# A change to a kernel

A Trainium2 kernel in raw Bass. Each change is traced through the code before it is run; then its result is given, and at the end why.

## The inputs

From the reference program:

~~~python
D_MODEL = 1024
BATCH = 1
SEQ = 256
DEPTH = 2
CHUNK = 64
HEAD_DIM = 64
A_HEADS = 8
A_WIDTH = A_HEADS * HEAD_DIM
A_LEFT_CHUNKS = 8
A_BAND = (A_LEFT_CHUNKS + 1) * CHUNK
REL_CLIP = 256
POOL_WINDOWS = (2, 4, 8, 16)
POOL_GROUPS = 4
POOL_GROUP_DIM = 128
B_WIDTH = POOL_GROUPS * POOL_GROUP_DIM
C_HEADS = 4
C_QK_WIDTH = C_HEADS * 2 * HEAD_DIM
C_V_DIM = 2 * HEAD_DIM
C_WIDTH = C_HEADS * C_V_DIM
Q_BLOCK = 128
ROPE_THETA = 500000.0
ROPE_DIM = HEAD_DIM // 4
N_BRANCH = 3
IN_SIZES = [A_WIDTH] * 3 + [B_WIDTH] + [C_QK_WIDTH] * 2 + [C_WIDTH] + [D_MODEL] * N_BRANCH
D_IN = sum(IN_SIZES)
N_EXPERTS = 64
TOP_K = 8
N_GROUPS = 8
TOPK_GROUPS = 4
EXPERT_DIM = 256
ROUTED_SCALE = 2.5
DISPATCH_BLOCK = 128
DN_ALPHA = (2 * DEPTH) ** 0.25
DN_BETA = (8 * DEPTH) ** -0.25
LN_EPS = 1e-5
RMS_EPS = 1e-5
kernel_name = "hybrid_chunk_causal_moe_trunk"
_drawn_inputs = setup_inputs
def setup_inputs(seed: int = 0) -> dict:
    key = jax.random.key(seed)
    ks = jax.random.split(key, 24)
    L, D, E, F = DEPTH, D_MODEL, N_EXPERTS, EXPERT_DIM
    def nrm(k, shape, scale):
        return jax.random.normal(k, shape, jnp.float32) * scale
    return {
        "x": nrm(ks[0], (BATCH, SEQ, D), 1.0),
        "w_in": nrm(ks[1], (L, D, D_IN), D ** -0.5),
        "rel_bias": nrm(ks[2], (L, A_HEADS, 2 * REL_CLIP + 1), 0.2),
        "pool_w": nrm(ks[3], (L, POOL_GROUPS, POOL_GROUP_DIM, POOL_GROUP_DIM), POOL_GROUP_DIM ** -0.5),
        "pool_scale": 1.0 + nrm(ks[4], (L, B_WIDTH), 0.05),
        "lambda_q1": nrm(ks[5], (L, HEAD_DIM), 0.1),
        "lambda_k1": nrm(ks[6], (L, HEAD_DIM), 0.1),
        "lambda_q2": nrm(ks[7], (L, HEAD_DIM), 0.1),
        "lambda_k2": nrm(ks[8], (L, HEAD_DIM), 0.1),
        "subln_g": 1.0 + nrm(ks[9], (L, C_V_DIM), 0.05),
        "w_branch_a": nrm(ks[10], (L, A_WIDTH, D), A_WIDTH ** -0.5),
        "w_branch_b": nrm(ks[11], (L, B_WIDTH, D), B_WIDTH ** -0.5),
        "w_branch_c": nrm(ks[12], (L, C_WIDTH, D), C_WIDTH ** -0.5),
        "w_out": nrm(ks[13], (L, D, D), D ** -0.5 * DN_BETA),
        "ln1_g": 1.0 + nrm(ks[14], (L, D), 0.05),
        "ln1_b": nrm(ks[15], (L, D), 0.02),
        "router_w": nrm(ks[16], (L, D, E), D ** -0.5),
        "router_bias": nrm(ks[17], (L, E), 0.01),
        "expert_w_gate_up": nrm(ks[18], (L, E, D, 2 * F), D ** -0.5),
        "expert_w_down": nrm(ks[19], (L, E, F, D), F ** -0.5 * DN_BETA),
        "shared_w_gate_up": nrm(ks[20], (L, D, 2 * F), D ** -0.5),
        "shared_w_down": nrm(ks[21], (L, F, D), F ** -0.5 * DN_BETA),
        "ln2_g": 1.0 + nrm(ks[22], (L, D), 0.05),
        "ln2_b": nrm(ks[23], (L, D), 0.02),
    }
def setup_inputs(seed=0):
    import zlib
    import numpy as np
    out = dict(_drawn_inputs(seed))
    spreads = {}
    factors = {}
    for name, (base, spread) in spreads.items():
        noise = np.random.default_rng([zlib.crc32(name.encode()), seed]).standard_normal(out[name].shape)
        drawn = base * np.exp(spread * noise) if base else spread * noise
        out[name] = __import__('jax').numpy.asarray(drawn.astype(out[name].dtype))
    for name, factor in factors.items():
        out[name] = (out[name] * factor).astype(out[name].dtype)
    return out
~~~

## The kernel

This version passes the check below. Parts that the changes do not touch are left out, as marked.

~~~python
# ... lines 1 to 3 stand in the diff
F32 = mybir.dt.float32
F32R = mybir.dt.float32r
BF16 = mybir.dt.bfloat16
I32 = mybir.dt.int32
ALU = mybir.AluOpType
ACT = mybir.ActivationFunctionType
AX = mybir.AxisListType.X
P = 128
D = 1024
KD = D // P
S = 256
TT = S // P
L = 2
CHUNK = 64
WIDTH = 512
KW = WIDTH // P
NE = 64
PAIRS = NE // 2
FE = 256
# ... lines 23 to 28 stand in the diff
ROUTED_SCALE = 2.5
ALPHA = (2 * L) ** 0.25
LN_EPS = 1e-5
RMS_EPS = 1e-5
REL_CLIP = 256
# ... lines 34 to 36 left out
ROPE_DIM = 16
CONST = {}
CONST_COLS = 0
for _name, _width in (("ident", P), ("cos", S), ("sin", S), ("rotate", P), ("mask", S), ("iota", SLOTS),
                      ("earlier", GROUPS * GROUPS), ("ones", P), ("ramp", 4 * 16), ("rounds", ROUNDS - 1), ("token", TT), ("tokens", S), ("before", P)):
    CONST[_name] = (CONST_COLS, CONST_COLS + _width)
    CONST_COLS += _width
Z_BLOCKS = [("va", 1024), ("qa", 0), ("ka", 512), ("qc", 2048), ("kc", 2560), ("vc", 3072), ("ub", 1536),
# ... lines 45 to 52 left out
def plan():
    sc = lambda i: [("scores", i, 0), ("scores", i, 1)]
    tr = lambda i: [("turn", i, j) for j in range(2 if unit(i)[0] == 0 else 1)]
    after = {
# ... lines 57 to 72 left out
INDEX = {task: n for n, task in enumerate(PLAN)}
# ... lines 74 to 79 left out
        for n, task in enumerate(PLAN):
# ... lines 81 to 96 left out
CHUNK_AT = {c: n for n, c in enumerate(CHUNKS)}
LAST_TASK = [("z", 2 * b + h, 0) if kind == "z" else ("branch", b, 2 * h + 1) for kind, b, h in CHUNKS if kind != "out"]
AFTER_TASK = {task: n + WBUFS for n, task in enumerate(LAST_TASK) if n + WBUFS < NC}
def low_tasks():
    at = {}
    for task, n in AFTER_TASK.items():
        first = INDEX[task]
        last = first
        while last + 1 < NT and PLAN[last + 1][0] not in ("z", "branch", "xt"):
            last += 1
        inside = [PLAN[k] for k in range(first, last + 1) if PLAN[k][0] == "scores" and PLAN[k][2] == 1]
        long = [PLAN[k] for k in range(first, last + 1) if PLAN[k] == ("rms", 0, 0)]
        at[inside[0] if inside else long[0] if long else PLAN[last]] = n
    return at
LOW_AT = low_tasks()
# ... lines 112 to 117 stand in the diff
          out):
    with ExitStack() as ctx:
        def sb(name, shape, dt=F32):
            return ctx.enter_context(nc.sbuf_tensor(name, shape, dt))
        def sem(name):
            return ctx.enter_context(nc.semaphore(name))
# ... lines 124 to 130 stand in the diff
        router_sb = sb("router_sb", [P, KD, NE])
# ... lines 132 to 138 stand in the diff
        neg_max = sb("neg_max", [P, 2, 4])
        sums = sb("sums", [P, 2, 4])
        recips = sb("recips", [P, 2, 4])
# ... lines 142 to 149 left out
        count_f = sb("count_f", [P, 1])
        over = sb("over", [P, ROUNDS - 1])
        count_i = sb("count_i", [P, L], I32)
# ... lines 153 to 162 stand in the diff
        def region(name, size):
            first = (nc.sbuf_base + 31) // 32 * 32
            sb(name, [P, size // 4])
            return lambda n, offset, shape, dt=F32: nc.alloc_sbuf_tensor_at(n, shape, dt, offset=first + offset)
        KB = 1024
        place = region("weights_region", 48 * KB)
        gu_a = place("gu_a", 0, [P, 2, KD, 2 * FE])
        dn_a = place("dn_a", 32 * KB, [P, 2, KF, D])
        w_hi = [place(f"w_hi{n}", 16 * n * KB, [P, KD, S], F32R) for n in range(WBUFS)]
        w_lo = [place(f"w_lo{n}", (16 * n + 8) * KB, [P, KD, S], F32R) for n in range(WBUFS)]
        place = region("x_region", 16 * KB)
        x_hi = place("x_hi", 0, [P, KD, S], F32R)
        x_lo = place("x_lo", 8 * KB, [P, KD, S], F32R)
        x_t = place("x_t", 0, [P, KD, S])
        dn_c = place("dn_c", 0, [P, 2, KF, D])
        score = place("score", 8 * KB, [P, TT, NE])
        choice = place("choice", 8 * KB + 512, [P, TT, NE])
        replaced = place("replaced", 9 * KB, [P, TT, NE])
        sel = place("sel", 9 * KB + 512, [P, TT, NE])
        top = place("top", 10 * KB, [P, TT * GROUPS, 8])
        beats = place("beats", 10 * KB + 512, [P, TT, GROUPS, GROUPS])
        ties = place("ties", 11 * KB, [P, TT, GROUPS, GROUPS])
        sh_silu = place("sh_silu", 12 * KB, [P, KF, S])[:]
        sh_t = place("sh_t", 14 * KB, [P, KF, S])[:]
        arena_at = (nc.sbuf_base + 31) // 32 * 32
        arena = sb("arena", [P, 20480])
        def view(at, *shape, dt=F32):
            size = 1
            for n in shape:
                size *= n
            words = size if dt == F32 else size // 2
            v = arena[:, at:at + words]
            if dt != F32:
                v = v.bitcast(dt)
            if len(shape) == 2:
                v = v.rearrange("p (a b) -> p a b", a=shape[0])
            elif len(shape) == 3:
                v = v.rearrange("p (a b c) -> p a b c", a=shape[0], b=shape[1])
            return v
        gu_b = view(0, 2, KD, 2 * FE)
# ... lines 203 to 211 stand in the diff
        qc_t, kc_t, vc = view(3072, KW, S), view(4096, KW, S), view(5120, TT, WIDTH)
        ub_t = view(6144, KW, S)
        probs = [view(7168, 4, S), view(8192, 4, S)]
        probs_t = view(9216, 4, 2, P)
        yc_t, mixed, pooled = view(11264, KW, S), view(12288, KW, S), view(13312, KW, S)
        bias_rev = view(14336, 8, S)
        yb_t = view(2048, KW, S)
        sig = view(0, KD, S)
        merged = view(18432, KD, S)
        merged_hi, merged_lo = x_hi, x_lo
        squares, rms = view(7168, KW, S), view(8192, KW, S)
        lam_in = view(12288, L, 4, CHUNK)
        before_in = view(18432, 1, P)[:, 0, :]
        q_t, k_t = [qa_t, qc_t], [ka_t, kc_t]
        part_at = [(16384, 17408), (14336, 15360), (16384, 17408)]
        y_hi_of, y_lo_of = [[nc.alloc_sbuf_tensor_at(f"y{n}_{part}", [P, KW, S], F32R, offset=arena_at + 4 * at[i])
                             for n, at in zip("abc", part_at)] for i, part in enumerate(("hi", "lo"))]
# ... lines 229 to 235 stand in the diff
        ident = const("ident")
        x_in = [sem(f"x_in{t}") for t in range(TT)]
# ... lines 238 to 275 left out
        ln_done = sem("ln_done")
# ... lines 277 to 280 left out
        gates_ready = sem("gates_ready")
# ... lines 282 to 285 left out
        s_ready = sem("s_ready")
        gathered = sem("gathered")
        xe_ready = sem("xe_ready")
# ... lines 289 to 294 left out
        slots_turned = sem("slots_turned")
        gate_s_ready = sem("gate_s_ready")
        onehot_t_ready = sem("onehot_t_ready")
# ... lines 298 to 310 left out
        def wait_evac(eng, l, task):
            _, b, uses = at(l, task)
            eng.wait_ge(bank_free[b], uses + 1)
# ... lines 314 to 321 left out
        def chunk_in(n):
            kind, b, h = CHUNKS[n]
            if kind == "z":
                return ring_w[:, BLOCK_OF_Z[b] % 2, :].rearrange("p (k n) -> p k n", k=KD)[:, :, S * h:S * h + S]
            if kind == "out":
                return ring_w[:, BLOCK_OF[kind, b] % 2, :].rearrange("p (k n) -> p k n", k=KD)[:, KW * h:KW * h + KW, :]
            return ring_w[:, BLOCK_OF[kind, b] % 2, :].rearrange("p (k n) -> p k n", k=KW)[:, :, WIDTH * h:WIDTH * h + WIDTH]
        def chunk_part(buffers, n):
# ... lines 330 to 337 stand in the diff
            return more * HALVES + (HALVES - SHORT_FROM // 2)
        def short_loops(more):
# ... lines 340 to 345 stand in the diff
                                 bias=eps[:, 0:1]).then_inc(std_ready, 1)
        def load_ln(eng, l, which):
            g, b = ((ln1_g, ln1_b), (ln2_g, ln2_b))[which]
            eng.dma_start(ln_gb[:, 0, :], g[l].partition_broadcast(P)).then_inc(ln_in, 16)
            eng.dma_start(ln_gb[:, 1, :], b[l].partition_broadcast(P)).then_inc(ln_in, 16)
        def load_bias(eng, l):
            head = 2 * REL_CLIP + 1
            rows = bass.AP(tensor=rel_bias.tensor, offset=rel_bias.offset + l * 8 * head + REL_CLIP - P + 1,
                           ap=[[1, P], [head, 8], [1, S]])
            eng.dma_start(bias_rev, rows).then_inc(bias_in, 16)
        def load_params(eng, l):
            eng.dma_start(router_sb[:], router_w[l].rearrange("(p k) e -> p k e", k=KD)).then_inc(params_in, 16)
# ... lines 358 to 360 left out
        def _(sp):
# ... lines 362 to 364 left out
            def load_block(l, n):
                kind, b = BLOCKS[n]
                slot, before = n % 2, n - 2
# ... lines 368 to 395 left out
                sp.dma_start(dst, src).then_inc(block_in[slot], 16)
            def load_up(l, slot, pair, experts=(0, 2)):
# ... lines 398 to 402 left out
                sp.dma_start(gu[slot][:, a:b], expert_w_gate_up[l, bass.ds(2 * pair + a, b - a)]
                             .rearrange("e (p k) n -> p e k n", k=KD)).then_inc(gu_in[slot], 16)
            def load_down(l, slot, pair):
                sp.dma_start(dn[slot], expert_w_down[l, bass.ds(2 * pair, 2)]
                             .rearrange("e (p k) n -> p e k n", k=KF)).then_inc(dn_in[slot], 16)
# ... lines 408 to 426 left out
            for l in range(L):
                for n in range(0 if l == 0 else 2, NB - 2):
# ... lines 429 to 436 left out
                    if n == 8:
                        if l:
                            sp.wait_ge(ln_done, TT * 2 * l)
# ... lines 440 to 459 left out
                if l + 1 < L:
                    sp.wait_ge(up_done, 2 * start + SHORT_FROM - 2)
# ... lines 462 to 468 left out
            for t in range(TT):
                sp.wait_ge(ln_done, TT * (2 * L - 1) + t + 1)
# ... lines 471 to 473 left out
        def _(pool):
            for l in range(L):
                pool.wait_ge(bias_in, 16 * (l + 1))
                pool.memset(bias_rev[0:CHUNK, :, 0:CHUNK], NEG).then_inc(bias_masked, 1)
                for task in PLAN:
# ... lines 479 to 483 left out
                    W = P * (qt + 1)
# ... lines 485 to 490 left out
                    else:
                        ins.then_inc(scaled, 1)
                        pool.wait_ge(scaled, l * 4 + i - 3)
                        pool.tensor_tensor(p[:, 0::2, :], p[:, 0::2, :], p[:, 1::2, :], ALU.add).then_inc(probs_ready, 1)
        @block.scalar
        def _(act):
            def split_high(l, n):
# ... lines 498 to 503 left out
                nc.scalar.copy(chunk_part(w_hi, n), chunk_in(n)).then_inc(w_hi_ready, 1)
# ... lines 505 to 510 left out
            for l in range(L):
                for task in PLAN:
# ... lines 513 to 523 left out
                    elif kind == "xt" and j < 3:
# ... lines 525 to 528 left out
                        if j:
                            nc.scalar.copy(xg_hi[:, j - 1],
                                           x_tok[:, j - 1, :].rearrange("p (q k) -> p k q", k=KD)).then_inc(xg_hi_ready, 1)
                    elif kind == "z":
                        wait_task(act, l, task)
                        name, half = Z_BLOCKS[i // 2][0], i % 2
# ... lines 535 to 577 left out
                    if task in (("pool", 1, 0), ("z", 21, 0)):
# ... lines 579 to 585 left out
                        nc.scalar.copy(y_hi_of[n][:], (yb_t, yc_t)[n - 1]).then_inc(y_hi_ready_of[n], 1)
# ... lines 587 to 590 left out
                    if kind == "branch" and i == 2:
                        act.wait_ge(merged_ready, 4 * l + j + 1)
                        nc.scalar.copy(merged_hi[:, 2 * j:2 * j + 2, :],
                                       merged[:, 2 * j:2 * j + 2, :]).then_inc(merged_hi_ready, 1)
                    if task == ("branch", 2, 3):
                        act.wait_ge(out_chunk_done, l + 1)
# ... lines 597 to 612 stand in the diff
                    act.wait_ge(up_done, n + 1)
                    nc.scalar.activation(hid[:], bank_up[:, 0:FE], ACT.Silu).then_inc(silu_ready, 1)
# ... lines 615 to 638 stand in the diff
                if l + 1 < L:
                    load_bias(act, l + 1)
# ... lines 641 to 646 left out
        def _(dve):
# ... lines 648 to 654 left out
            v.memset(hid[:], 0.0).then_inc(hid_clear, 1)
            def setup():
                dve.wait_ge(x_in[0], 32)
# ... lines 658 to 664 stand in the diff
                v.memset(eps[:, 1:2], RMS_EPS).then_inc(setup_done, 1)
                dve.wait_ge(setup_done, 6)
            def first_low():
                dve.wait_ge(w_hi_ready, 1)
                lo, full, hi = chunk_part(w_lo, 0), chunk_in(0), chunk_part(w_hi, 0)
                for c in range(2):
                    ks = slice(KW * c, KW * c + KW)
                    v.tensor_tensor(lo[:, ks, :], full[:, ks, :], hi[:, ks, :].bitcast(F32),
# ... lines 673 to 677 left out
            def merged_low(l, j):
                dve.wait_ge(merged_hi_ready, 4 * l + j + 1)
                rows = slice(2 * j, 2 * j + 2)
                v.tensor_tensor(merged_lo[:, rows, :], merged[:, rows, :], merged_hi[:, rows, :].bitcast(F32),
# ... lines 682 to 704 left out
            def norm_stats(l, which, t):
                    k = 2 * l + which
                    row = x_tok[:, t, :]
                    for h in range(2):
# ... lines 709 to 712 left out
                        part = x_tok[:, t, 512 * h:512 * h + 512]
# ... lines 714 to 719 left out
            def norm_apply(l, which, t):
# ... lines 721 to 729 left out
                    v.scalar_tensor_tensor(out=row, in0=row, scalar=rstd[:, t:t + 1], in1=ln_gb[:, 1, :],
                                           op0=ALU.mult, op1=ALU.add).then_inc(ln_done, 1)
# ... lines 732 to 811 left out
            def gating(l):
                step(v.tensor_tensor(score[:], score[:], sel[:], ALU.mult))
                settle()
                step(v.tensor_reduce(wsum[:], score[:], AX, ALU.add))
# ... lines 816 to 822 left out
                step(v.tensor_copy(gate_parts[:, :, :, 0], gate_f[:]))
                settle()
                step(v.tensor_tensor(gate_parts[:, :, :, 1], gate_f[:], gate_parts[:, :, :, 0].bitcast(F32), ALU.subtract))
                settle()
            def later_rounds(l):
                wait_evac(dve, l, ("rank", 0, 0))
                step(v.tensor_tensor(over[:], count_f[:, 0:1].to_broadcast([P, ROUNDS - 1]), const("rounds"), ALU.is_gt))
                settle()
                step(v.tensor_reduce(count_f[:], over[:], AX, ALU.add))
                settle()
                v.tensor_scalar(count_i[:, l:l + 1], count_f[:], 0.0, None, ALU.add).then_inc(count_ready, 1)
                for r in range(1, ROUNDS):
# ... lines 835 to 849 stand in the diff
                    kind, i, j = task
                    b = bank(l, task)
# ... lines 852 to 854 left out
                    if kind == "xt" and i == 0:
# ... lines 856 to 862 left out
                    elif kind == "xt" and j == 3:
                        wait_task(dve, l, task)
                        free(v.tensor_copy(x_tile(x_t, j), b[:].rearrange("p (c n) -> p c n", c=4)), l, task)
                        for t in range(TT):
                            dve.wait_ge(xg_hi_ready, TT * l + t + 1)
                            v.tensor_tensor(xg_lo[:, t], x_tok[:, t, :].rearrange("p (q k) -> p k q", k=KD),
                                            xg_hi[:, t].bitcast(F32), ALU.subtract).then_inc(xg_lo_ready, 1)
                    elif kind == "scores":
                        branch, qt, g = unit(i)
                        W = P * (qt + 1)
# ... lines 873 to 875 left out
                        if branch == 0:
# ... lines 877 to 879 left out
                            add = bias_rev[:, m:m + 3:2, 0:W][:, :, ::-1]
                        else:
                            add = const("mask")[:, S - W:S].unsqueeze(1).to_broadcast([P, 2, W])
# ... lines 883 to 886 left out
                        if j == 1:
# ... lines 888 to 895 left out
                            if branch == 1:
                                step(ins)
                                settle()
                                odd = recips[:, i % 2, 1::2]
# ... lines 900 to 916 left out
                    elif kind == "rope":
# ... lines 918 to 928 left out
                        v.tensor_tensor(raw, plain, turned, ALU.add).then_inc(rope_ready, 1)
# ... lines 930 to 943 left out
                    elif kind == "branch":
# ... lines 945 to 951 left out
                        else:
                            add = pooled[:, 2 * (j % 2):2 * (j % 2) + 2, :]
# ... lines 954 to 985 left out
                    if task == ("router", 0, 0):
                        route(l)
                        dve.wait_ge(shared_up_done, 2 * (l + 1))
                        dve.wait_ge(sh_silu_ready, l + 1)
                        v.tensor_tensor(sh_t, sh_silu, bank_shared[1][:].rearrange("p (c n) -> p c n", c=2),
# ... lines 991 to 1047 stand in the diff
                norm_stats(l, 1, 0)
                norm_apply(l, 1, 0)
                norm_stats(l, 1, 1)
# ... lines 1051 to 1055 left out
        def _(pe):
            mm = nc.tensor.matmul
# ... lines 1058 to 1065 left out
            def route_tile(l, t):
                for k in range(KD):
                    if k % KW == 0:
                        wait_evac(pe, l, ("xt", 1, 2 * t + k // KW))
# ... lines 1070 to 1072 left out
            def shared_up(half, t):
                weights = slot_of_block(BLOCK_OF["shared_up", 0], KD)
                tokens = slice(P * t, P * t + P)
                for c in range(2):
                    col = FE * half + P * c
# ... lines 1078 to 1081 left out
            def first_tile(l, u, t):
                n = CHUNK_AT["z", 0, u]
                tokens = slice(P * t, P * t + P)
                b = bank(l, ("z", u, 0))
                pe.wait_ge(w_hi_ready, NC * l + n + 1)
                for a, w in ((0, 0), (0, 1), (1, 0)) if l else ((0, 0), (1, 0), (0, 1)):
                    for k in range(KD):
                        if k % KW == 0:
                            if a:
                                wait_evac(pe, l, ("xt", 0, 2 * t + k // KW))
# ... lines 1092 to 1104 left out
            for l in range(L):
                for task in PLAN:
# ... lines 1107 to 1130 left out
                    if kind == "xt":
# ... lines 1132 to 1139 left out
                        else:
                            pe.wait_ge(ln_done, TT * (2 * l - 1 + i) + t + 1)
# ... lines 1142 to 1148 left out
                    elif kind == "z":
# ... lines 1150 to 1153 left out
                        for c in range(2):
                            cols = slice(P * c, P * c + P)
# ... lines 1156 to 1164 left out
                    elif kind == "scores":
                        branch, qt, g = unit(i)
                        W = P * (qt + 1)
# ... lines 1168 to 1172 left out
                        rows = slice(CHUNK * j, CHUNK * j + CHUNK)
# ... lines 1174 to 1184 left out
                    elif kind == "pv":
# ... lines 1186 to 1188 left out
                        if i in (0, 4):
                            first = 0 if branch == 0 else 10
                            wait_evac(pe, l, ("z", first, 0))
                            wait_evac(pe, l, ("z", first + 1, 0))
# ... lines 1193 to 1218 left out
                    elif kind == "branch":
# ... lines 1220 to 1228 left out
                        for c in range(2):
                            cols = slice(P * (2 * (j % 2) + c), P * (2 * (j % 2) + c) + P)
# ... lines 1231 to 1237 left out
                    elif kind == "rank":
# ... lines 1239 to 1241 left out
                        mm(b[:, 0:NE], before_b[:], sel_b[:, 0, :], start=True, stop=True)
                        mm(b[:, NE:2 * NE], ones_b[:], sel_b[:, 0, :], start=True, stop=False)
                        mm(b[:, NE:2 * NE], before_b[:], sel_b[:, 1, :], start=False, stop=True)
                        mm(b[:, 2 * NE:3 * NE], ones_b[:], sel_b[:, 0, :], start=True, stop=False)
                        ins = mm(b[:, 2 * NE:3 * NE], ones_b[:], sel_b[:, 1, :], start=False, stop=True)
                    ins.then_inc(bank_ready, 1)
                    if l and task in (("xt", 0, 1), ("xt", 0, 3)):
# ... lines 1249 to 1251 left out
                    if task == ("xt", 1, 1):
# ... lines 1253 to 1256 left out
                    elif task == ("xt", 1, 3):
                        shared_up(1, 0)
# ... lines 1259 to 1282 stand in the diff
                    n = BLOCK_OF["shared_down", 0]
                    for k in range(KF):
                        ins = mm(acc[t][h][:], sh_t[:, k, P * t:P * t + P],
                                 ring_w[:, n % 2, D * k + 512 * h:D * k + 512 * h + 512],
                                 start=(k == 0), stop=(k == KF - 1))
                    return ins
                def combine(half, last=False):
                    for t in range(TT):
                        for part in (y_hi, y_lo):
                            ins = mm(acc[t][half][:], onehot_t[:, P * t:P * t + P], part[:, 512 * half:512 * half + 512],
                                     start=False, stop=True, skip_group_check=True)
# ... lines 1294 to 1324 stand in the diff
                    pe.wait_ge(dn_in[slot], 16 * loads)
                    for h in range(2):
                        for k in range(KF):
                            for e in range(2):
                                ins = mm((bank_other, bank_up)[h][SLOTS * e:SLOTS * e + SLOTS, :],
                                         hid_t[:, k, SLOTS * e:SLOTS * e + SLOTS],
                                         dn[slot][:, e, k, 512 * h:512 * h + 512], start=(k == 0), stop=(k == KF - 1))
                        ins.then_inc(y_done, 1)
# ... lines 1333 to 1363 stand in the diff
                combine(1, last=True)
def _constants():
    import numpy as np
# ... lines 1367 to 1371 left out
    half = ROPE_DIM // 2
# ... lines 1373 to 1376 left out
    for base in (0, CHUNK):
        for n in range(half):
            for at in (base + n, base + half + n):
                cos[at], sin[at] = np.cos(ang[:, n]), np.sin(ang[:, n])
            rotate[base + half + n, base + n] = -1.0
            rotate[base + n, base + half + n] = 1.0
# ... lines 1383 to 1422 left out
~~~

## The check

Each version is built for the chip and then run in the instruction-level simulator with its race detector on. The run must end, and the outputs must be finite and agree with the reference within bounds. A version can fail by a data race, a semaphore race, a deadlock, NaN or inf, wrong values, a read of memory that it has not written, or a refusal by the build. The simulator fills memory that was never written with NaN and refuses most reads of bytes that still belong to an earlier tile.

## Change 1, to the kernel above

~~~diff
--- before.py
+++ after.py
@@ -1,3 +1,4 @@
+from collections import namedtuple
 from contextlib import ExitStack
 import concourse.bass as bass
 from concourse import mybir
@@ -23,6 +24,8 @@
 KF = FE // P
 SLOTS = 64
 USED = 56
+WIDE = 3
+WIDE_GROUPS = 8
 ROUNDS = -(-S // USED)
 GROUPS = 8
 TOPK_GROUPS = 4
@@ -112,6 +115,17 @@
 assert len(LOW_AT) == len(AFTER_TASK)
 BLOCK_OF_Z = {b: n for n, (kind, b) in enumerate(BLOCKS) if kind == "z"}
 BLOCK_OF = {(kind, b): n for n, (kind, b) in enumerate(BLOCKS) if kind != "z"}
+Group = namedtuple("Group", "m base width half")
+def gathers(width):
+    return [(k,) for k in range(KD)] if width == WIDE else [(2 * q, 2 * q + 1) for q in range(KD // 2)]
+def gathers_in(step, width, following):
+    if following is None:
+        return (), ()
+    if following.width == WIDE:
+        return (((0, 1), (2,)), ((3, 4), (5,)), ((6,), (7,)))[step]
+    if width == WIDE:
+        return (((0,), (1,)), ((2,), ()), ((3,), ()))[step]
+    return (((0,), (1,)), ((2,), (3,)))[step]
 def build(nc, x, w_in, rel_bias, pool_w, pool_scale, lambda_q1, lambda_k1, lambda_q2, lambda_k2, subln_g,
           w_branch_a, w_branch_b, w_branch_c, w_out, ln1_g, ln1_b, router_w, router_bias,
           expert_w_gate_up, expert_w_down, shared_w_gate_up, shared_w_down, ln2_g, ln2_b, consts, lambda_init,
@@ -124,7 +138,6 @@
         ring_w = sb("ring_w", [P, 2, 4096])
         x_tok = sb("x_tok", [P, TT, D])
         cst = sb("cst", [P, CONST_COLS - P])
-        ln_gb = sb("ln_gb", [P, 2, D])
         pool_w_sb = sb("pool_w_sb", [P, KW, P])
         pool_s_sb = sb("pool_s_sb", [P, L, KW])
         subln_sb = sb("subln_sb", [P, L])
@@ -132,7 +145,7 @@
         rbias_sb = sb("rbias_sb", [P, L, NE])
         before_b = sb("before_b", [P, P], BF16)
         ones_b = sb("ones_b", [P, P], BF16)
-        gate_s = sb("gate_s", [P, 2])
+        gate_s = sb("gate_s", [P, WIDE])
         eps = sb("eps", [P, 2])
         nlam = sb("nlam", [P, L])
         lam_sum = sb("lam_sum", [P, L, 2])
@@ -153,10 +166,10 @@
         slot_of = sb("slot_of", [P, TT, ROUNDS * NE + 4])
         gate_f = sb("gate_f", [P, TT, NE])
         gate_parts = sb("gate_parts", [P, TT, NE, 2], F32R)
-        picks = sb("picks", [P, TT, 2, 6], F32R)
-        token_s = sb("token_s", [P, 2])
-        onehot = sb("onehot", [P, TT, 2 * P], F32R)
-        xe_odd = sb("xe_odd", [P, KD, 4 * USED])
+        picks = sb("picks", [P, TT, WIDE, 6], F32R)
+        token_s = sb("token_s", [P, WIDE])
+        onehot = sb("onehot", [P, TT, WIDE * P], F32R)
+        y_lo = sb("y_lo", [P, D], F32R)
         onehot_t = sb("onehot_t", [P, S], F32R)
         hid = sb("hid", [P, FE])
         hid_t = sb("hid_t", [P, KF, P])
@@ -203,9 +216,11 @@
         dn_b = view(8192, 2, KF, D)
         xg_hi, xg_lo = [nc.alloc_sbuf_tensor_at(name, [P, TT, KD, P], F32R, offset=arena_at + 4 * at)
                         for name, at in (("xg_hi", 12288), ("xg_lo", 14336))]
-        xe_t = [view(16384, KD, 4 * USED), xe_odd[:]]
-        y_hi = nc.alloc_sbuf_tensor_at("y_hi", [P, D], F32R, offset=arena_at + 4 * 18432)
-        y_lo = nc.alloc_sbuf_tensor_at("y_lo", [P, D], F32R, offset=arena_at + 4 * 19456)
+        XE = 2 * WIDE * USED
+        place = region("xe_region", 4 * KD * XE)
+        xe_even, ln_gb = place("xe_even", 0, [P, KD, XE]), place("ln_gb", 0, [P, 2, D])
+        xe_t = [xe_even[:], view(16384, KD, XE)]
+        y_hi = nc.alloc_sbuf_tensor_at("y_hi", [P, D], F32R, offset=arena_at + 4 * 19072)
         gu = [gu_a[:], gu_b, ring_w[:].rearrange("p e (k n) -> p e k n", k=KD)]
         dn = [dn_a[:], dn_b, dn_c[:]]
         qa_t, ka_t, va = view(0, KW, S), view(1024, KW, S), view(2048, TT, WIDTH)
@@ -229,7 +244,10 @@
         banks = [ctx.enter_context(nc.psum_tensor(f"bank{n}", [P, 512], F32)) for n in range(8)]
         acc = [[banks[2 * t + h] for h in range(2)] for t in range(TT)]
         bank_shared = acc[0]
-        bank_gather, bank_even, bank_odd, bank_t = banks[4:8]
+        bank_even, bank_odd = banks[5:7]
+        bank_gather = [banks[4], banks[7]]
+        PICKED = 448
+        bank_picks = banks[4][:, PICKED:PICKED + 6 * WIDE]
         def const(name):
             a, b = CONST[name]
             return cst[:, a:b]
@@ -330,8 +348,7 @@
             part = buffers[n % WBUFS][:]
             return part if CHUNKS[n][0] == "z" else part.rearrange("p (k a) n -> p k (a n)", k=KW)
         HALVES = PAIRS // 2
-        TWELVE, LONG = 12, 2
-        SHORT_FROM = 2 + TWELVE * LONG
+        SHORT_FROM = WIDE * WIDE_GROUPS + 2
         IN_LONG = SHORT_FROM // 3 + 1
         assert SHORT_FROM % 3 == 2 and SHORT_FROM % 2 == 0 and SHORT_FROM < PAIRS
         def short_steps(more):
@@ -340,6 +357,10 @@
             return more * (HALVES // 2) + (HALVES - SHORT_FROM // 2 - 1) // 2
         def loads_before(l, shorts, slot):
             return l * (IN_LONG - 1) if slot == 2 else l * IN_LONG + shorts
+        def triple(start, l, g):
+            return Group(start - 4 * l + g, 4 * start + 16 * l + KD * g, WIDE, g % 2)
+        def double(start, l, t, half):
+            return Group(start - 4 * l + WIDE_GROUPS + t, 4 * start + 16 * l + KD * WIDE_GROUPS + KD // 2 * t, 2, half)
         def norm_std(act, l, which, t):
             act.wait_ge(var_ready, TT * (2 * l + which) + t + 1)
             nc.scalar.activation(std[:, t:t + 1], mean_var[:, t, 1:2], ACT.Sqrt,
@@ -597,16 +618,16 @@
                         split_high(l, NC - 1)
                     if task == ("branch", 2, 3):
                         norm_std(act, l, 0, 0)
-                    if task == ("xt", 1, 2):
-                        act.wait_ge(ln_done, TT * 2 * l + TT)
-                        load_ln(act, l, 1)
                 if l + 1 < L:
                     load_params(act, l + 1)
-                def gather_out(m, q, half):
-                    act.wait_ge(gathered, 4 * m + q + 1)
-                    nc.scalar.copy(xe_t[half][:, 2 * q:2 * q + 2, :],
-                                   bank_gather[:, 0:8 * USED].rearrange("p (c n) -> p c n", c=2)).then_inc(xe_ready, 1)
-                def pair_step(n, odd, following=None, half=0, last=False):
+                def gather_out(g, q):
+                    ks = gathers(g.width)[q]
+                    cols = 2 * g.width * USED
+                    act.wait_ge(gathered, g.base + q + 1)
+                    nc.scalar.copy(xe_t[g.half][:, ks[0]:ks[-1] + 1, 0:cols],
+                                   bank_gather[q % 2][:, 0:len(ks) * cols].rearrange("p (c n) -> p c n", c=len(ks))
+                                   ).then_inc(xe_ready, 1)
+                def pair_step(n, odd, step=0, width=2, following=None, last=False):
                     bank_up, bank_other = (bank_even, bank_odd)[::-1 if odd else 1]
                     if last and odd and l + 1 < L:
                         split_high(l + 1, 2)
@@ -615,24 +636,27 @@
                     if last and not odd and l + 1 < L:
                         split_high(l + 1, 0)
                         split_high(l + 1, 1)
-                    if following is not None:
-                        for q in (2 * odd, 2 * odd + 1):
-                            gather_out(following, q, half)
+                    if last and not odd:
+                        load_ln(act, l, 1)
+                    for qs in gathers_in(step, width, following):
+                        for q in qs:
+                            gather_out(following, q)
                     for h in range(2):
                         act.wait_ge(y_done, 2 * n + h + 1)
                         nc.scalar.copy(y_hi[:, 512 * h:512 * h + 512], (bank_other, bank_up)[h][:]).then_inc(y_hi_ready, 1)
-                for q in range(4):
-                    gather_out(start, q, 0)
-                for n in range(2):
-                    pair_step(2 * start + n, n, start + 1, 1)
-                with act.Fori(0, LONG) as i:
-                    for u in range(TWELVE):
-                        pair_step(2 * start + TWELVE * i + 2 + u, u % 2, start + TWELVE // 2 * i + 2 + u // 2, u // 2 % 2)
+                for q in range(KD):
+                    gather_out(triple(start, l, 0), q)
+                for n in range(WIDE * WIDE_GROUPS):
+                    g = n // WIDE + 1
+                    following = triple(start, l, g) if g < WIDE_GROUPS else double(start, l, 0, 0)
+                    pair_step(2 * start + n, n % 2, n % WIDE, WIDE, following)
+                for u in range(2):
+                    pair_step(2 * start + WIDE * WIDE_GROUPS + u, u, u, 2, double(start, l, 1, 1))
                 more = more_rounds(act, l)
                 with act.Fori(0, short_loops(more)) as i:
                     for u in range(4):
-                        pair_step(2 * start + 4 * i + SHORT_FROM + u, u % 2, 2 * i + start + SHORT_FROM // 2 + 1 + u // 2,
-                                  u // 2 % 2)
+                        pair_step(2 * start + 4 * i + SHORT_FROM + u, u % 2, u % 2, 2,
+                                  double(start, l, 2 * i + 2 + u // 2, u // 2))
                 start = start + more * HALVES + HALVES
                 pair_step(2 * start - 2, 0, last=True)
                 pair_step(2 * start - 1, 1, last=True)
@@ -658,7 +682,7 @@
                 dve.wait_ge(const_in, 32)
                 v.tensor_copy(before_b[:], before_in).then_inc(setup_done, 1)
                 v.tensor_copy(ones_b[:], const("ones")).then_inc(setup_done, 1)
-                v.tensor_copy(picks[:, :, :, 4:6], const("token").unsqueeze(2).unsqueeze(3).to_broadcast([P, TT, 2, 2])
+                v.tensor_copy(picks[:, :, :, 4:6], const("token").unsqueeze(2).unsqueeze(3).to_broadcast([P, TT, WIDE, 2])
                               ).then_inc(setup_done, 1)
                 v.memset(eps[:, 0:1], LN_EPS).then_inc(setup_done, 1)
                 v.memset(slot_of[:, :, ROUNDS * NE:], -float(S)).then_inc(setup_done, 1)
@@ -835,15 +859,17 @@
                     step(v.tensor_scalar(slot_of[:, :, r * NE:(r + 1) * NE], slot_of[:, :, 0:NE], float(-USED * r), None,
                                          ALU.add))
                 settle()
-            def slots(col):
-                iota = const("iota").unsqueeze(1).unsqueeze(1).to_broadcast([P, TT, 4, SLOTS])
-                rank = slot_of[:, :, bass.ds(col, 4)].unsqueeze(3).to_broadcast([P, TT, 4, SLOTS])
-                v.tensor_tensor(onehot[:].rearrange("p t (e c) -> p t e c", e=4), rank, iota,
+            def slots(col, width):
+                experts = 2 * width
+                iota = const("iota").unsqueeze(1).unsqueeze(1).to_broadcast([P, TT, experts, SLOTS])
+                rank = slot_of[:, :, bass.ds(col, experts)].unsqueeze(3).to_broadcast([P, TT, experts, SLOTS])
+                v.tensor_tensor(onehot[:, :, 0:P * width].rearrange("p t (e c) -> p t e c", e=experts), rank, iota,
                                 ALU.is_equal).then_inc(s_ready, 1)
-            def gates(col):
-                for u in range(2):
-                    v.tensor_copy(picks[:, :, u, 0:4].rearrange("p t (e a) -> p t e a", e=2),
-                                  gate_parts[:, :, bass.ds(col + 2 * u, 2), :]).then_inc(gates_ready, 1)
+            def gates(col, width):
+                for u in range(width):
+                    ins = v.tensor_copy(picks[:, :, u, 0:4].rearrange("p t (e a) -> p t e a", e=2),
+                                        gate_parts[:, :, bass.ds(col + 2 * u, 2), :])
+                ins.then_inc(gates_ready, 1)
             start = 0
             for l in range(L):
                 for task in PLAN:
@@ -991,57 +1017,65 @@
                                         ALU.mult).then_inc(sh_ready, 1)
                     if task == ("rank", 0, 0):
                         ranks(l)
-                        slots(0)
+                        slots(0, WIDE)
                         gating(l)
-                        gates(0)
+                        gates(0, WIDE)
                         later_rounds(l)
-                def picked(m, group, behind=True):
-                    dve.wait_ge(slots_turned, m + 1)
-                    if behind:
-                        dve.wait_ge(onehot_t_ready, 2 * m)
-                    got = bank_t[:, 0:12].rearrange("p (u n) -> p u n", u=2)
+                def picked(g, behind, col, gate_col, width):
+                    dve.wait_ge(slots_turned, g.m + 1)
+                    if behind is not None:
+                        dve.wait_ge(onehot_t_ready, behind)
+                    got = bank_picks[:, 0:6 * g.width].rearrange("p (u n) -> p u n", u=g.width)
                     for e in range(2):
                         rows = slice(SLOTS * e, SLOTS * e + SLOTS)
-                        v.tensor_reduce(gate_s[rows, :], got[rows, :, 2 * e:2 * e + 2], AX, ALU.add).then_inc(gate_s_ready, 1)
-                    v.tensor_copy(token_s[:], got[:, :, 4]).then_inc(gate_s_ready, 1)
-                    slots(4 * (group + 1))
-                    gates(4 * ((group + 1) & (HALVES - 1)))
-                def pair_step(n, m, odd, combined_before, following=None):
+                        v.tensor_reduce(gate_s[rows, 0:g.width], got[rows, :, 2 * e:2 * e + 2], AX,
+                                        ALU.add).then_inc(gate_s_ready, 1)
+                    v.tensor_copy(token_s[:, 0:g.width], got[:, :, 4]).then_inc(gate_s_ready, 1)
+                    slots(col, width)
+                    gates(gate_col, width)
+                def pair_step(n, g, odd, step, combined_before):
                     bank_up, bank_other = (bank_even, bank_odd)[::-1 if odd else 1]
-                    dve.wait_ge(gate_s_ready, 3 * m + 3)
+                    dve.wait_ge(gate_s_ready, 3 * g.m + 3)
                     dve.wait_ge(silu_ready, n + 1)
-                    v.scalar_tensor_tensor(out=hid[:], in0=hid[:], scalar=gate_s[:, odd:odd + 1], in1=bank_up[:, FE:2 * FE],
+                    v.scalar_tensor_tensor(out=hid[:], in0=hid[:], scalar=gate_s[:, step:step + 1], in1=bank_up[:, FE:2 * FE],
                                            op0=ALU.mult, op1=ALU.mult).then_inc(hid_ready, 1)
                     dve.wait_ge(hid_turned, n + 1)
                     v.tensor_copy(hid_t[:], bank_up[:, 0:FE].rearrange("p (k n) -> p k n", k=KF)).then_inc(hid_t_ready, 1)
                     if combined_before is not None:
                         dve.wait_ge(combined, combined_before)
-                    v.tensor_scalar(onehot_t[:], const("tokens"), token_s[:, odd:odd + 1], None, ALU.is_equal).then_inc(onehot_t_ready, 1)
+                    v.tensor_scalar(onehot_t[:], const("tokens"), token_s[:, step:step + 1], None, ALU.is_equal).then_inc(onehot_t_ready, 1)
                     for h in range(2):
                         dve.wait_ge(y_hi_ready, 2 * n + h + 1)
                         part = slice(512 * h, 512 * h + 512)
                         v.tensor_tensor(y_lo[:, part], (bank_other, bank_up)[h][:], y_hi[:, part].bitcast(F32),
                                         ALU.subtract).then_inc(y_ready, 1)
-                    if following is not None:
-                        picked(m + 1, following)
-                picked(start, 0, behind=l > 0)
-                for n in range(2):
-                    pair_step(2 * start + n, start, n, 2 * start - l + 1 if n else None, 1 if n else None)
-                with dve.Fori(0, LONG) as i:
-                    for u in range(TWELVE):
-                        n = 2 * start + TWELVE * i + 2 + u
-                        following = TWELVE // 2 * i + 2 + u // 2
-                        pair_step(n, start + following - 1, u % 2, n - l, following if u % 2 else None)
+                def picked_double(g, pairs, t):
+                    half = WIDE * WIDE_GROUPS // 2 + t + 1
+                    picked(g, pairs, 4 * half, 4 * (half & (HALVES - 1)), 2)
+                picked(triple(start, l, 0), 2 * start if l else None, 2 * WIDE, 2 * WIDE, WIDE)
+                for n in range(WIDE * WIDE_GROUPS):
+                    g, step_of = divmod(n, WIDE)
+                    pair_step(2 * start + n, triple(start, l, g), n % 2, step_of, 2 * start + n - l if n else None)
+                    if step_of == WIDE - 1 and g + 1 < WIDE_GROUPS:
+                        after = 2 * WIDE * (g + 2)
+                        picked(triple(start, l, g + 1), 2 * start + n + 1, after, after, WIDE if g + 2 < WIDE_GROUPS else 2)
+                picked_double(double(start, l, 0, 0), 2 * start + WIDE * WIDE_GROUPS, 0)
+                for u in range(2):
+                    n = 2 * start + WIDE * WIDE_GROUPS + u
+                    pair_step(n, double(start, l, 0, 0), u, u, n - l)
+                picked_double(double(start, l, 1, 1), 2 * start + SHORT_FROM, 1)
                 more = more_rounds(dve, l)
                 with dve.Fori(0, short_loops(more)) as i:
                     for u in range(4):
                         n = 2 * start + 4 * i + SHORT_FROM + u
-                        following = 2 * i + SHORT_FROM // 2 + 1 + u // 2
-                        pair_step(n, start + following - 1, u % 2, n - l, following if u % 2 else None)
+                        t = 2 * i + 1 + u // 2
+                        pair_step(n, double(start, l, t, (1 + u // 2) % 2), u % 2, u % 2, n - l)
+                        if u % 2:
+                            picked_double(double(start, l, t + 1, u // 2), n + 1, t + 1)
                 start = start + more * HALVES + HALVES
                 for u in range(2):
                     n = 2 * start - 2 + u
-                    pair_step(n, start - 1, u, n - l)
+                    pair_step(n, double(start - HALVES, l, 3, 1), u, u, n - l)
                     if u == 0 and l + 1 < L:
                         for c in range(WBUFS):
                             split_low(l + 1, c)
@@ -1259,24 +1293,25 @@
                     elif kind == "router":
                         for half in range(2):
                             shared_up(half, 1).then_inc(shared_up_done, 1)
-                def gather(m, q):
+                def gather(g, q):
                     if q == 0:
-                        pe.wait_ge(s_ready, m + 1 + l)
-                    if q:
-                        pe.wait_ge(xe_ready, 4 * m + q)
-                    for c in range(2):
-                        k = 2 * q + c
+                        pe.wait_ge(s_ready, g.m + 1 + l)
+                    if q >= 2:
+                        pe.wait_ge(xe_ready, g.base + q - 1)
+                    cols = 2 * g.width * USED
+                    for c, k in enumerate(gathers(g.width)[q]):
                         for t in range(TT):
                             for part in (xg_hi, xg_lo):
-                                picked = onehot[:, t, :].rearrange("p (e s) -> p e s", e=4)[:, :, 0:USED]
-                                ins = mm(bank_gather[:, 4 * USED * c:4 * USED * c + 4 * USED], part[:, t, k, :], picked,
+                                picked = onehot[:, t, 0:P * g.width].rearrange("p (e s) -> p e s", e=2 * g.width)[:, :, 0:USED]
+                                ins = mm(bank_gather[q % 2][:, cols * c:cols * c + cols], part[:, t, k, :], picked,
                                          start=(t == 0 and part is xg_hi), stop=(t == TT - 1 and part is xg_lo))
                     ins.then_inc(gathered, 1)
-                    if q == 3:
-                        pe.wait_ge(gates_ready, 2 * (m + l) + 2)
-                        for u in range(2):
+                    if q == len(gathers(g.width)) - 1:
+                        pe.wait_ge(xe_ready, g.base + q)
+                        pe.wait_ge(gates_ready, g.m + l + 1)
+                        for u in range(g.width):
                             for t in range(TT):
-                                ins = mm(bank_t[:, 6 * u:6 * u + 6], onehot[:, t, P * u:P * u + P], picks[:, t, u, :],
+                                ins = mm(bank_picks[:, 6 * u:6 * u + 6], onehot[:, t, P * u:P * u + P], picks[:, t, u, :],
                                          start=(t == 0), stop=(t == TT - 1))
                         ins.then_inc(slots_turned, 1)
                 def down_shared(t, h):
@@ -1294,31 +1329,34 @@
                         if last:
                             ins.then_inc(acc_done, 1)
                     return ins
-                def pair_step(n, m, half, first, odd, slot, loads, last=False):
+                def pair_step(n, g, odd, step, slot, loads, following=None, first=False):
                     bank_up, bank_other = (bank_even, bank_odd)[::-1 if odd else 1]
+                    early, late = gathers_in(step, g.width, following)
                     pe.wait_ge(gu_in[slot], (32 if slot == 2 else 16) * loads)
                     if not first:
                         pe.wait_ge(y_ready, 2 * n - 1)
                     for k in range(KD):
-                        if not odd and k % 2 == 0:
-                            pe.wait_ge(xe_ready, 4 * m + k // 2 + 1)
+                        if step == 0:
+                            per = KD // len(gathers(g.width))
+                            if k % per == 0:
+                                pe.wait_ge(xe_ready, g.base + k // per + 1)
                         for e in range(2):
-                            c = USED * (2 * odd + e)
-                            ins = mm(bank_up[SLOTS * e:SLOTS * e + USED, :], xe_t[half][:, k, c:c + USED],
+                            c = USED * (2 * step + e)
+                            ins = mm(bank_up[SLOTS * e:SLOTS * e + USED, :], xe_t[g.half][:, k, c:c + USED],
                                      gu[slot][:, e, k, :], start=(k == 0), stop=(k == KD - 1))
                     ins.then_inc(up_done, 1)
-                    if not last:
-                        gather(m + 1, 2 * odd)
+                    for q in early:
+                        gather(following, q)
                     if not first:
                         pe.wait_ge(y_ready, 2 * n)
                         pe.wait_ge(onehot_t_ready, n)
                         combine(0)
+                    for q in late:
+                        gather(following, q)
                     pe.wait_ge(hid_ready, n + 1)
                     for k in range(KF):
                         ins = nc.tensor.transpose(bank_up[:, P * k:P * k + P], hid[:, k::KF], ident)
                     ins.then_inc(hid_turned, 1)
-                    if not last:
-                        gather(m + 1, 2 * odd + 1)
                     if not first:
                         combine(1).then_inc(combined, 1)
                     pe.wait_ge(hid_t_ready, n + 1)
@@ -1333,31 +1371,37 @@
                 by_bank = {at(l, task)[1]: task for task in PLAN}
                 pe.wait_ge(xg_hi_ready, TT * (l + 1))
                 pe.wait_ge(xg_lo_ready, TT * (l + 1))
-                wait_evac(pe, l, by_bank[0])
+                for b in (0, 3):
+                    wait_evac(pe, l, by_bank[b])
                 block_ready(l, BLOCK_OF["shared_down", 0])
                 pe.wait_ge(sh_ready, l + 1)
                 for q in range(4):
                     ins = down_shared(q // 2, q % 2)
-                    gather(start, q)
+                    gather(triple(start, l, 0), 2 * q)
+                    gather(triple(start, l, 0), 2 * q + 1)
                 ins.then_inc(shared_down, 1)
-                for b in range(1, 4):
+                for b in (1, 2):
                     wait_evac(pe, l, by_bank[b])
-                for n in range(2):
-                    pair_step(2 * start + n, start, 0, n == 0, n, n, loads_before(l, shorts, n) + 1)
-                for i in range(LONG):
-                    for u in range(TWELVE):
-                        slot = (2 + u) % 3
-                        pair_step(2 * start + TWELVE * i + 2 + u, start + TWELVE // 2 * i + 1 + u // 2, (1 + u // 2) % 2, False,
-                                  u % 2, slot, loads_before(l, shorts, slot) + TWELVE // 3 * i + (2 + u) // 3 + 1)
+                for n in range(WIDE * WIDE_GROUPS):
+                    g, step = divmod(n, WIDE)
+                    following = triple(start, l, g + 1) if g + 1 < WIDE_GROUPS else double(start, l, 0, 0)
+                    pair_step(2 * start + n, triple(start, l, g), n % 2, step, n % 3, loads_before(l, shorts, n % 3) + n // 3 + 1,
+                              following, first=n == 0)
+                for u in range(2):
+                    n = WIDE * WIDE_GROUPS + u
+                    pair_step(2 * start + n, double(start, l, 0, 0), u, u, n % 3, loads_before(l, shorts, n % 3) + n // 3 + 1,
+                              double(start, l, 1, 1))
                 more = more_rounds(pe, l)
                 with pe.Fori(0, short_loops(more)) as i:
                     for u in range(4):
-                        pair_step(2 * start + 4 * i + SHORT_FROM + u, 2 * i + start + SHORT_FROM // 2 + u // 2, (1 + u // 2) % 2,
-                                  False, u % 2, u % 2, loads_before(l, shorts, u % 2) + 2 * i + u // 2 + IN_LONG + 1)
+                        t = 2 * i + 1 + u // 2
+                        pair_step(2 * start + 4 * i + SHORT_FROM + u, double(start, l, t, (1 + u // 2) % 2), u % 2, u % 2, u % 2,
+                                  loads_before(l, shorts, u % 2) + 2 * i + u // 2 + IN_LONG + 1,
+                                  double(start, l, t + 1, u // 2))
                 shorts = shorts + short_steps(more)
                 start = start + more * HALVES + HALVES
                 for u in range(2):
-                    pair_step(2 * start - 2 + u, start - 1, 1, False, u, u, loads_before(l + 1, shorts, u), last=True)
+                    pair_step(2 * start - 2 + u, double(start - HALVES, l, 3, 1), u, u, u, loads_before(l + 1, shorts, u))
                 pe.wait_ge(onehot_t_ready, 2 * start)
                 pe.wait_ge(y_ready, 4 * start)
                 combine(0, last=True)
~~~

### Trace

1. Hunks in order.
- Imports and constants: `WIDE = 3`, `WIDE_GROUPS = 8`, `Group`, `gathers`, `gathers_in`.
- Allocations: `ln_gb` and `xe_odd` leave; `gate_s`, `picks`, `token_s`, `onehot` widen to 3; `y_lo` becomes its own tensor.
- Placement: `xe_region` holds `xe_even` with `ln_gb` aliased on it; the odd half is `view(16384, KD, 336)`; `y_hi` moves to word 19072.
- PSUM: gathers alternate between banks[4] and banks[7]; picks go to banks[4] columns 448 to 465.
- Helpers: `triple`, `double`.
- ACT: `load_ln(act, l, 1)` moves from ("xt", 1, 2) to the last even pair step; `gather_out` and the loops change.
- DVE: `slots`, `gates` (one increment instead of two), `picked`, `pair_step`, loops.
- PE: `gather`, `pair_step`, the entry waits on banks 0 and 3, loops.

2. Space. XE = 2·3·56 = 336, so the region is 4·8·336 = 10752 bytes. Added: 10752 + 4096 (`y_lo`) + 1024 (`onehot`) + 48 (`picks`) + 8 = 15928. Removed: 8192 + 7168 = 15360. Growth is 568 bytes. The large tensors now sum as: ring 32768, x_tok 8192, cst 6424, pool_w 2048, router 2048, rbias 512, before/ones 512, slot_of 2592, gate_f 512, gate_parts 1024, picks 144, onehot 3072, y_lo 4096, onehot_t/hid/hid_t 3072, weights 49152, x_region 16384, arena 81920, xe 10752: 225224 bytes. The Trainium skill's SBUF page gives 229376 active bytes, and about 208 KiB after descriptor scratch. The old sum, about 224660, already exceeded 208 KiB and built, so the full scratch is evidently not taken here. At most about 4150 bytes remain for small tensors, eight lines of which are left out. The printed ones need about 0.5 KiB. A small risk stays.

3. Arena overlap. The odd half ends at 16384 + 2688 = 19072, exactly where `y_hi` begins; `y_hi` ends at 20096, below 20480. `xg_hi` and `xg_lo` end at 16384. `ln_gb` needs 8192 of 10752 bytes. No live overlap inside the expert phase.

4. Does the first gather overwrite `ln_gb` while LN1 still reads it? Group 0 is half 0, `xe_even`. ACT writes after `gathered`, which PE posts after `xg_lo_ready` reaches TT*(l+1); DVE posts that after its LN1 work, and the ("xt", 1, ·) transposes wait on `ln_done`. Closed by that chain.

5. Does the new `load_ln` overwrite live `xe_even`? With more = 0, pairs 24,25 are t=0, 26,27 t=1, 28,29 t=2 (half 0), 30,31 t=3 (half 1). The load stands after `act.wait_ge(up_done, n + 1)` with n = 2·start−2, pair 30. PE issues pair 29's up matmuls earlier, and matmuls complete in program order by the skill's TensorE page. No `following` writes the region afterwards. The SP branch at n == 8 in layer 1 waits `ln_done` 4, after LN2. The load itself is issued before DVE reaches `norm_apply(l, 1, 0)`.

6. Counters. Per layer there are 8 triples of 8 gathers and 4+16·more doubles of 4: 80+64·more. The next base is 4·16(more+1)+16 = 80+64·more, equal. Groups: 12+16·more; next `start - 4*l` = 16+16·more−4, equal. The last group uses `double(start - HALVES, l, 3, 1)`: for layer 0 with more = 0, m = 11 and base = 76; t=3 gives the same. `s_ready` gets one initial increment plus one per `picked`, so `g.m + 1 + l` fits. `gates_ready` now has one increment per call and the wait is `g.m + l + 1`. `slots_turned` and three `gate_s_ready` per group agree.

7. Expert columns. Initial 0; triple 0 prepares 6; triple g+1 prepares 6(g+2), so triple 7 prepares 48 with width 2. Doubles prepare 4·13=52, 56, 60, then 64 for t=3, inside `ROUNDS * NE + 4`. The gate column wraps to 0 by `& (HALVES - 1)`. Pair 25 takes columns 50,51 of the group at 48.

8. Do `gates` copies without increments race? Only u = width−1 posts. The skill states VectorE is strict FIFO, and the old code already relied on a later DVE increment for earlier DVE reads of `bank_t`. The reads of `picks` by PE end before `slots_turned`, on which `picked` waits.

9. PSUM bank 4 sharing. A triple occupies 336 columns, a double 2·224 = 448, picks start at 448. For the last q (7 or 3) the gather is in bank 7, and picks wait `xe_ready, g.base + q`, so the copy of q−1 out of bank 4 has finished. Thus the `start` that clears the bank's bits meets no open sum, and ACT is not reading the bank. DVE reads picks after `slots_turned`; the next write to bank 4 is the following q=0, which waits on `s_ready` from `slots`, queued behind those reads. ACT's next bank 4 read follows that gather. No ACT/DVE read pair collides.

10. Bank 7 reuse: following q=1 has no own wait. It stands after step 0's up matmuls, whose k = 7 wait (or k = 6 for doubles) requires all copies of the current group. For q≥2, `base + q - 1` means copy q−2 is done. At layer entry the waits are on by_bank[0] and [3]; the mapping of task banks is left out, but the later waits on 1 and 2 precede the even/odd banks' first use, consistent with 4..7.

11. Deadlock in a triple step? Step 0: q0, q1, then q2 needs copy 0; ACT copies 0,1,2 before waiting `y_done`. Step 1: q3 needs copy 1, q4 copy 2, q5 copy 3; ACT is past silu and copies 3,4,5. Step 2: q6 needs copy 4, q7 copy 5, picks copy 6; ACT has copied 6 before it awaits `gathered` for 7. Triple 7 to double: q3 early in step 2, picks need copy 2 from step 1. Double to double: q3 late, picks need copy 2 in the same step. `s_ready` for g+1 comes from `picked(g)`, which needs only the previous pair finished and `slots_turned` for g, both earlier on PE. No cycle.

12. `xe_t` reuse: ACT writes g+1's half after group g's step 0 `up_done`, past group g−1's matmuls. `token_s` is overwritten after `onehot_t_ready` 2·start+n+1, the count through that pair. `gate_s` has its last reader behind `hid_turned`. Onehot readers end at `slots_turned`.

13. Short loop, i=0: u=0,1 use t=1 half 1, following t=2 half 0; u=2,3 use t=2, following t=3 half 1, the same on ACT, DVE and PE. Slots n%3 and loads n//3+1 reproduce the old values: n=25 gives slot 1, load 9; old i=1, u=11 gives slot 1, 4+13//3+1 = 9.

14. Operands: 336 and 448 columns fit a 512-column bank; gathered partitions start at 0, up outputs at 0 and 64 as before. `gate_s[rows, 0:width]` matches the [64, width] reduction, and all 128 picks rows are written.

15. Weighing: no certain fault emerges. The riskiest new access is the picks write in the gather bank, closed by `pe.wait_ge(xe_ready, g.base + q)` together with the `s_ready` wait; next is the aliased `ln_gb` load, closed by `up_done`. Residual risks are the unseen small tensors in the SBUF sum and unseen bank mapping. The forecast is a pass.

Verdict before the run: it passes the check (chance of passing: 85 in 100).

### Result

The version passed the check. It also gave the right result on a Trainium2 chip.

## Why change 1 passed

A near version failed with a data race:

~~~text
PsumBankConflict: PSUM bank conflict (core 0): Activation READ(bank7) and the earlier PE WRITE(bank7) both use PSUM bank 7, partitions 0-31, and nothing orders them: the earlier instruction is PE instruction #1927 and engine Activation is only synchronized with PE instructions through #1921.
Prior Instruction I-7115 :  PE Matmult out=[dt.float32@bank7_set+460:[[512, 128], [1, 6]]] in=[dt.float32r@picks_set+30:[[36, 128], [1, 6]], dt.float32r@onehot_set+640:[[768, 128], [1, 128]]] start_tensor_calc=False stop_tensor_calc=True tile_size=(128, 128) tile_position=(0, 0)  update:S[slots_turned]++1
[cut]
~~~

From that version to this one:

~~~diff
--- before.py
+++ after.py
@@ -248,5 +248,5 @@
         bank_gather = [banks[4], banks[7]]
         PICKED = 448
-        bank_picks = banks[7][:, PICKED:PICKED + 6 * WIDE]
+        bank_picks = banks[4][:, PICKED:PICKED + 6 * WIDE]
         def const(name):
             a, b = CONST[name]
@@ -1308,4 +1308,5 @@
                     ins.then_inc(gathered, 1)
                     if q == len(gathers(g.width)) - 1:
+                        pe.wait_ge(xe_ready, g.base + q)
                         pe.wait_ge(gates_ready, g.m + l + 1)
                         for u in range(g.width):
~~~

The easiest place to break is the picks product, which shares a PSUM bank with the gathers that ACT copies out.

In the near version `bank_picks` lay in banks[7]. The last gather, q = 7 of a triple or 3 of a double, also goes to banks[7] through `bank_gather[q % 2]`. ACT reads it after only `act.wait_ge(gathered, g.base + q + 1)`.

The message names the PE write at bank7 + 460, which is 448 + 6·2, so u = 2. `picks_set+30` and `onehot_set+640` give t = 1. It is therefore the last of six picks matmuls of a triple, #1927. ACT is ordered only through #1921, six earlier, likely the last gather matmul; the reader is then likely that gather's `nc.scalar.copy`.

Here the picks use banks[4], away from the last gather. `pe.wait_ge(xe_ready, g.base + q)` then makes PE wait for copy q−1, the last read of banks[4]. The move alone, without that wait, was not run.

The next write to banks[4], the following q = 0, waits on `s_ready`, posted by `slots` after DVE's reads of the picks.

The message supplies the rule that two engines on one bank and partitions need an order; the skill's PSUM page says the same by bank and quadrant, even at different columns.

The trace in hindsight. The forecast was right. Step 9 decided it: the last gather in bank 7, picks in bank 4, and the wait on copy q−1.

The sum in step 2 holds on a recount. CONST_COLS is 1734, and the tensor has `CONST_COLS - P` = 1606 columns, so 6424 bytes. The total of 225224 bytes and the growth of 568 agree with it.

Step 10 rested on the omitted task-to-bank mapping, and step 2 on omitted small tensors. The pass shows that the space suffices and that the simulator met no conflict at layer entry. The separate chip run gave the right result.

To carry over. When a small matmul result is packed into a bank that also takes double-buffered gathers, find which copy may still be reading that bank at the write, and check for a wait that covers that copy, since disjoint columns do not help.
